# A change to a kernel

A Trainium2 kernel in raw Bass. Each change is traced through the code before it is run; then its result is given, and at the end why.

## The inputs

From the reference program:

~~~python
D_MODEL = 1024
BATCH = 1
SEQ = 512
DEPTH = 2
DEC_BATCH = 8
DEC_SEQ = 4
PAST_LEN = 2048
PAGE_SIZE = 128
N_META = 16
BLOCK = 128
META_PAD = BLOCK - N_META
CHUNK_A = 128
CHUNK_C = 64
H_A = 4
DK_A = 128
DV_A = 128
H_B = 8
DH_B = 64
H_C = 4
DK_C = 128
DV_C = 256
GATE_RANK = 16
GATE_TAU = 16.0
SB_BIAS_INIT = -6.5
D_FF = 4 * D_MODEL
N_EVEN = (DEPTH + 1) // 2
N_ODD = DEPTH // 2
MIX_EVEN = H_A * DV_A + H_B * DH_B
MIX_ODD = H_C * DV_C
EVEN_SPLITS = (H_A * DK_A, H_A * DK_A, H_A * DV_A, H_A * DV_A, H_A, H_A, H_B * DH_B, H_B * DH_B, H_B * DH_B)
ODD_SPLITS = (H_C * DK_C, H_C * DK_C, H_C * DV_C, H_C * DV_C, GATE_RANK)
EVEN_IN = sum(EVEN_SPLITS)
ODD_IN = sum(ODD_SPLITS)
EPS = 1e-6
kernel_name = "hybrid_mlstm_stickbreak_gla_decode_step"
f32 = jnp.float32
_drawn_inputs = setup_inputs
def setup_inputs(seed: int = 0) -> dict:
    key = jax.random.key(seed)
    ks = jax.random.split(key, 24)
    n_pages = PAST_LEN // PAGE_SIZE
    n_pool = (DEC_BATCH * n_pages * 5) // 4
    nrm = jax.random.normal
    page_table = jax.random.permutation(ks[8], n_pool)[:DEC_BATCH * n_pages].reshape(DEC_BATCH, n_pages).astype(jnp.int32)
    b_gate_even = jnp.concatenate([0.1 * nrm(ks[12], (N_EVEN, H_A)), 3.0 + 0.1 * nrm(ks[13], (N_EVEN, H_A))], axis=-1)
    return {
        "x_prompt": nrm(ks[0], (BATCH, SEQ, D_MODEL), f32),
        "x_sample": nrm(ks[1], (DEC_BATCH, DEC_SEQ, D_MODEL), f32),
        "cache_sb_k": nrm(ks[2], (N_EVEN, n_pool, PAGE_SIZE, H_B, DH_B), f32),
        "cache_sb_v": nrm(ks[3], (N_EVEN, n_pool, PAGE_SIZE, H_B, DH_B), f32),
        "state_mlstm_c": nrm(ks[4], (N_EVEN, DEC_BATCH, H_A, DK_A, DV_A), f32),
        "state_mlstm_n": nrm(ks[5], (N_EVEN, DEC_BATCH, H_A, DK_A), f32),
        "state_mlstm_m": nrm(ks[6], (N_EVEN, DEC_BATCH, H_A), f32),
        "state_gla_s": 0.1 * nrm(ks[7], (N_ODD, DEC_BATCH, H_C, DK_C, DV_C), f32),
        "page_table": page_table,
        "meta_tokens": nrm(ks[9], (N_META, D_MODEL), f32),
        "norm_gains": 1.0 + 0.02 * nrm(ks[10], (DEPTH, 4, D_MODEL), f32),
        "w_in_even": nrm(ks[11], (N_EVEN, D_MODEL, EVEN_IN), f32) * D_MODEL ** -0.5,
        "b_gate_even": b_gate_even,
        "b_sb_even": SB_BIAS_INIT + 0.3 * nrm(ks[23], (N_EVEN, H_B), f32),
        "g_head_even": 1.0 + 0.02 * nrm(ks[14], (N_EVEN, H_A * DV_A), f32),
        "w_out_even": nrm(ks[15], (N_EVEN, MIX_EVEN, D_MODEL), f32) * MIX_EVEN ** -0.5,
        "w_in_odd": nrm(ks[16], (N_ODD, D_MODEL, ODD_IN), f32) * D_MODEL ** -0.5,
        "w_gate_up_odd": nrm(ks[17], (N_ODD, GATE_RANK, H_C * DK_C), f32) * GATE_RANK ** -0.5,
        "b_gate_up_odd": 0.1 * nrm(ks[18], (N_ODD, H_C * DK_C), f32),
        "g_head_odd": 1.0 + 0.02 * nrm(ks[19], (N_ODD, H_C * DV_C), f32),
        "w_out_odd": nrm(ks[20], (N_ODD, MIX_ODD, D_MODEL), f32) * MIX_ODD ** -0.5,
        "w_up": nrm(ks[21], (DEPTH, D_MODEL, D_FF), f32) * D_MODEL ** -0.5,
        "w_down": nrm(ks[22], (DEPTH, D_FF, D_MODEL), f32) * D_FF ** -0.5,
    }
def setup_inputs(seed=0):
    import zlib
    import numpy as np
    out = dict(_drawn_inputs(seed))
    spreads = {}
    factors = {}
    for name, (base, spread) in spreads.items():
        noise = np.random.default_rng([zlib.crc32(name.encode()), seed]).standard_normal(out[name].shape)
        drawn = base * np.exp(spread * noise) if base else spread * noise
        out[name] = __import__('jax').numpy.asarray(drawn.astype(out[name].dtype))
    for name, factor in factors.items():
        out[name] = (out[name] * factor).astype(out[name].dtype)
    return out
~~~

## The kernel

This version passes the check below. Parts that the changes do not touch are left out, as marked.

~~~python
from contextlib import ExitStack
import numpy as np
import concourse.bass as bass
from concourse import mybir
D = 1024
P = 128
KB = D // P
SEQ, N_META, DEC_B, DEC_T = 512, 16, 8, 4
N_SAMP = DEC_B * DEC_T
N_TOK = SEQ + N_SAMP + N_META
HALF = N_TOK // 2
N_TILE = SEQ // P
SAMP0, META0 = SEQ, SEQ + N_SAMP
T4 = N_SAMP + N_META
H_A, H_B, H_C = 4, 8, 4
# ... lines 16 to 25 left out
SLAB = SLAB_TILES * P
MLP_GROUPS = D_FF // 512
S_EVEN, S_OUT, S_MLP, S_ODD = 14, 4, 4 * MLP_GROUPS, 12
SLAB0 = {"even": 0, "out0": 14, "mlp0": 18, "odd": 50, "out1": 62, "mlp1": 66}
# ... lines 30 to 34 left out
C_END = C_QRY + DEC_T
def constants():
# ... lines 37 to 42 left out
    grp = np.where(i[:T4] < N_SAMP, i[:T4] // DEC_T, DEC_B)
# ... lines 44 to 46 left out
    for h in range(H_A):
        c[h, C_SEL + h * P:C_SEL + (h + 1) * P] = 1
    c[:N_SAMP, C_SEQM:C_SEQM + DEC_B] = (i[:N_SAMP, None] // DEC_T) == np.arange(DEC_B)[None, :]
    c[:N_SAMP, C_NEWM:C_NEWM + N_SAMP] = same[:N_SAMP, :N_SAMP] & (i[:N_SAMP, None] < i[None, :N_SAMP])
    c[:, C_HEAD:C_HEAD + H_B] = (i[:, None] % (H_B * DEC_T) // DEC_T) == np.arange(H_B)[None, :]
    c[:, C_QRY:C_QRY + DEC_T] = (i[:, None] % DEC_T) == np.arange(DEC_T)[None, :]
    return c
def reset_row():
    r = np.ones((P, N_TOK), np.float32)
    r[:, 0:SEQ:P] = 0
    r[:, SAMP0:META0:DEC_T] = 0
    r[:, META0] = 0
    return r
def level_masks(n, decode, levels):
    i = np.arange(n)
    out = np.zeros((n, len(levels), n), np.int32)
    for a, w in enumerate(levels):
        m = i[:, None] == i[None, :]
        if w:
            m = (i[:, None] // (2 * w) == i[None, :] // (2 * w)) & (i[:, None] % (2 * w) < w) & (i[None, :] % (2 * w) >= w)
            if 2 * w > DEC_T:
# ... lines 68 to 70 left out
class Own:
    def __init__(self, eng, sem):
        self.eng, self.sem, self.n, self.loop, self.per = eng, sem, 0, 0, 0
    def link(self, ins):
        self.n += 1
        ins.then_inc(self.sem, 1)
        self.eng.wait_ge(self.sem, self.loop + self.n)
    def start(self, i, per):
        self.loop, self.per, self.n0 = i * per, per, self.n
    def end(self, trips):
        assert self.n - self.n0 == self.per, f"steps per iteration: {self.n - self.n0}"
        self.n, self.loop = self.n0 + trips * self.per, 0
def build(nc, x, weights, w_gate, w_gdn, w_gup, k_cache, v_cache, pages, c_in, gla_in, m_in, gains, g_even, g_odd,
          b_gate, b_gup, b_sb, b_sbrow, b_sbcol, const, reset, masks, masks4,
          y_out, kv_out, c_prompt, c_sample, m_prompt, m_sample, s_prompt, s_sample):
# ... lines 86 to 88 left out
    with ctx:
        sbuf0 = (nc.sbuf_base + 63) // 64 * 64
        def at(name, off, shape, dt=f32):
            return nc.alloc_sbuf_tensor_at(name, shape, dt, offset=sbuf0 + off)
        def sem(name):
            return ctx.enter_context(nc.semaphore(name))
        ROW = N_TOK * 4
        o_hT = 0
        o_M = o_hT + KB * ROW
        o_xn = o_M + 24 * ROW
        o_raw = o_xn + KB * ROW
        o_hi = o_raw + 2 * SLAB * 4
        o_lo = o_hi + 2 * SLAB * 4
        o_pj = o_lo + 2 * SLAB * 4
        o_c = o_pj + N_EVEN_BLK * ROW
        o_s = o_c + (C_END * 4 + 31) // 32 * 32
        hT = at("hT", o_hT, [P, KB, N_TOK])
        xhi = at("xhi", o_M, [P, KB, N_TOK], f32r)
        xlo = at("xlo", o_M + KB * ROW, [P, KB, N_TOK], f32r)
        dhi = at("dhi", o_M + 16 * ROW, [P, 4, N_TOK], f32r)
        dlo = at("dlo", o_M + 20 * ROW, [P, 4, N_TOK], f32r)
        xn = at("xn", o_xn, [P, KB, N_TOK])
# ... lines 111 to 113 left out
        pj = at("pj", o_pj, [P, N_EVEN_BLK, N_TOK])
        relu = at("relu", o_pj + 24 * ROW, [P, 2, HALF])
        rsq = at("rsq", o_pj + 25 * ROW, [P, 2, HALF])
        rstd = at("rstd", o_pj + 26 * ROW, [P, 2, HALF])
        cst = at("cst", o_c, [P, C_END])
        gn = at("gn", o_s, [P, 2, 4, KB])
        gev = at("gev", o_s + 256, [P, H_A])
# ... lines 121 to 124 left out
        bg = at("bg", o_s + 512, [H_A, 2])
        nbf = at("nbf", o_s + 544, [H_A, 1])
# ... lines 127 to 130 left out
        mst = at("mst", o_s + 1152, [H_A, DEC_B])
        grow = at("grow", o_s + 1184, [H_A, 2, N_TOK])
        assert sbuf0 + o_s + 1184 + 2 * ROW <= nc.sbuf_usable_end
        ident = cst[:, C_ID:C_ID + P]
        ones = cst[:, C_ONE:C_ONE + P]
        after = cst[:, C_U:C_U + P]
# ... lines 137 to 147 stand in the diff
        den = at("den", o, [P, 5]); o += 32
        rec = at("rec", o, [P, 5]); o += 32
        ssq = at("ssq", o, [P, 5]); o += 32
        rs5 = at("rs5", o, [P, 5]); o += 32
        selh = at("selh", o, [H_A, P]); o += 512
        qkv = at("qkv", o, [P, 3, N_TOK]); o += 3 * ROW
        kw = at("kw", o, [P, 5, P]); o += 2560
        vx = at("vx", o, [P, 5, P + 1]); o += 2624
        dec = at("dec", o, [P, N_TOK]); o += ROW
        sT = at("sT", o, [P, N_TOK]); o += ROW
        Cs = at("Cs", o, [P, 5, P + 1]); o += 2624
        qm = at("qm", o, [P, 288]); o += 1152
        hx = at("hx", o, [P, 5, P + 1]); o += 2624
# ... lines 161 to 175 stand in the diff
        spn = at("spn", o, [N_SAMP, 256]); o += 1024
        assert o <= o_xn
        o = o_raw
        zg = at("zg", o, [P, N_PAGES, ROWN]); o += 2048
        lg = at("lg", o, [P, 2, N_PAGES, ROWN]); o += 4096
        osn = at("osn", o, [P, 256]); o += 1024
        qs = at("qs", o, [P, 4, 40]); o += 640
        assert o <= o_raw + SLAB * 4
        o = o_pj + 4 * ROW
        WZ = 1280
        WA = WZ + SEQ + N_META
        z = at("z", o, [P, WA]); o += 4 * WA
        lz = at("lz", o, [P, WA]); o += 4 * WA
        sp = at("sp", o, [P, WA]); o += 4 * WA
# ... lines 190 to 209 stand in the diff
            v_tr v_ev r_a r_e c0ld m_a m_sq d_q d_z d_sp d_A d_w d_o d_zs d_l d_t d_e a_x a_x2 a_e b_x wgl gd_ps gd_ok g_lg g_nb g_a g_l g_ex g_E g_el g_x g_p g_c grst h_cp h_tr h_kv h_kvs h_S h_t4 h_s0 h_rs h_y h_yt h_mix h_a h_sg h_o h_q h_b sst sfree
            """.split()
        S = {n: sem(n) for n in NAMES}
        def expv(act, out, in_, **k):
            return act.activation(out, in_, ACT.Exp, **k)
        RAW = [sem("raw0"), sem("raw1")]
        CREDIT = 16
        def load_pairs(sp_, first, last):
            with sp_.Fori(first // 2, last // 2) as i:
                for par in range(2):
                    sp_.wait_ge(S["lo"], i * 2 + (par + 1))
                    sp_.dma_start(raw[:, par], weights[bass.ds(i * 2 + par, 1), :, :, :]
                                  .rearrange("a p t c -> (a p) t c")).then_inc(RAW[par], 16)
        def split_hi(act, half_s, par):
            act.wait_ge(RAW[par], half_s * 16 + 16)
            act.activation(whi[:, par], raw[:, par], ACT.Copy).then_inc(S["hi"], 1)
        def split_lo(dve, half_s, par):
            dve.wait_ge(S["hi"], half_s * 2 + (par + 1))
            dve.tensor_tensor(wlo[:, par], raw[:, par], whi[:, par].bitcast(f32), ALU.subtract).then_inc(S["lo"], 1)
        def product(pe, out, par, t, hi, lo, first, last):
            pe.matmul(out, whi[:, par, t, :], hi, start=first, stop=False)
            pe.matmul(out, whi[:, par, t, :], lo, start=False, stop=False)
            return pe.matmul(out, wlo[:, par, t, :], hi, start=False, stop=last)
        NS = {"even": S_EVEN, "out0": S_OUT, "odd": S_ODD, "out1": S_OUT}
        PJ0 = {"even": 0, "out0": S_EVEN, "odd": S_EVEN + S_OUT, "out1": S_EVEN + S_OUT + S_ODD}
        COLS = [slice(0, HALF), slice(HALF, N_TOK)]
        def proj_pe(pe, name):
            s0, n0 = SLAB0[name], PJ0[name]
            with pe.Fori(0, NS[name] // 2) as i:
                for par in range(2):
                    pe.wait_ge(S["lo"], i * 2 + (s0 + par + 3))
                    for f in range(2):
                        for h in range(2):
                            bank = 4 * par + 2 * f + h
                            pe.wait_ge(S[("pj_act", "pj_dve")[h]], i * 4 + (2 * n0 + 2 * par + f + 1 + CREDIT - 4))
                            for k in range(KB):
# ... lines 246 to 270 stand in the diff
            eng.wait_ge(S["pj_dve"], n)
        def mlp_pe(pe, L):
            s0, d0, u0 = SLAB0[f"mlp{L}"], 128 * L + CREDIT, 64 * L
            with pe.Fori(0, MLP_GROUPS) as g:
                for par in range(2):
                    pe.wait_ge(S["lo"], g * 4 + (s0 + par + 3))
                    for f in range(2):
                        for h in range(2):
# ... lines 279 to 283 left out
                            mm.then_inc(S["up_done"], 1)
                for par in range(2):
                    pe.wait_ge(S["lo"], g * 4 + (s0 + par + 5))
                    for h in range(2):
                        if par == 0:
                            pe.wait_ge(S["u_lo"], g * 8 + (u0 + 9 + h))
                        for d in range(4):
# ... lines 291 to 298 left out
                            mm.then_inc(S["dn_done"], 1)
        def mlp_act(act, L):
            s0, d0, u0 = SLAB0[f"mlp{L}"], 128 * L + CREDIT, 64 * L
            def group(g, last=False):
                for par in range(2):
                    if par == 0:
                        act.wait_ge(S["dn_done"], g * 16 + d0)
                    else:
                        act.wait_ge(S["up_done"], g * 8 + (u0 + 4))
                    split_hi(act, g * 2 + (s0 + par + 1) // 2, 1 - par)
                    for f in range(2):
                        for h in range(2):
                            j = 4 * par + 2 * f + h
                            act.wait_ge(S["up_done"], g * 8 + (u0 + j + 1))
# ... lines 313 to 316 left out
                act.wait_ge(S["up_done"], g * 8 + (u0 + 8))
                split_hi(act, g * 2 + (s0 + 2) // 2, 1)
                if not last:
                    act.wait_ge(S["dn_done"], g * 16 + (d0 + 8))
                    split_hi(act, g * 2 + (s0 + 4) // 2, 0)
            with act.Fori(0, MLP_GROUPS - L) as g:
# ... lines 323 to 325 left out
        def mlp_dve(dve, L):
            s0, d0, u0 = SLAB0[f"mlp{L}"], 128 * L + CREDIT, 64 * L
            own.link(dve.memset(pj[:, 0:8, :], 0.0))
            def group(g, last=False):
# ... lines 330 to 340 left out
                for par in range(2):
                    if par == 1 and not last:
                        split_lo(dve, g * 2 + (s0 + 4) // 2, 0)
                    for h in range(2):
                        for d in range(4):
                            dve.wait_ge(S["dn_done"], g * 16 + (d0 + 8 * par + 4 * h + d + 1))
                            y = pj[:, 4 * par + d, COLS[h]]
                            dve.tensor_tensor(y, ps[:, 4 * h + d, 0:HALF], y, ALU.add).then_inc(S["d_dve"], 1)
            with dve.Fori(0, MLP_GROUPS - L) as g:
# ... lines 350 to 388 left out
        def split_x(dve, q):
            for h in range(2):
                dve.wait_ge(S["n_hi"], 2 * q + h + 1)
                dve.tensor_tensor(xlo[:, :, COLS[h]], xn[:, :, COLS[h]], xhi[:, :, COLS[h]].bitcast(f32), ALU.subtract)\
                   .then_inc(S["n_lo"], 1)
        def postnorm_dve(dve, n, L, g):
            for h in range(2):
# ... lines 396 to 400 left out
                dve.tensor_tensor(hT[:, :, COLS[h]], hT[:, :, COLS[h]], xn[:, :, COLS[h]], ALU.add).then_inc(S["n_h"], 1)
# ... lines 402 to 404 left out
        def split_mix_dve(dve, q, parts):
            for j, (src, dst) in enumerate(parts):
                dve.wait_ge(S["n_hi"], 2 * q + j + 1)
                dve.tensor_tensor(xlo[:, dst:dst + 4, :], pj[:, src:src + 4, :], xhi[:, dst:dst + 4, :].bitcast(f32),
                                  ALU.subtract).then_inc(S["n_lo"], 1)
        def gates_pe(pe):
            pe.wait_ge(S["n_xn"], 2)
            pe.wait_ge(S["cld"], 16 * N_CONST)
# ... lines 413 to 415 left out
            mm.then_inc(S["gate"], 1)
            pe.wait_ge(S["gate_ev"], 4)
        def gates_act(act):
            act.wait_ge(S["gate"], 1)
            act.wait_ge(S["rows1"], 1)
            for h in range(2):
                act.activation(grow[:, 0, COLS[h]], ps[0:H_A, 4 + h, 0:HALF], ACT.Identity, bias=bg[:, 0:1])\
                   .then_inc(S["gate_ev"], 1)
# ... lines 424 to 430 stand in the diff
                act.activation(t, src, fn, **kw_).then_inc(S["r_a"], 1)
                act.wait_ge(S["r_a"], k + 1)
            act.wait_ge(S["rows2"], 1)
            for r in (R_W, R_WK, R_T):
                act.activation(rows[:, r, :], rows[:, r, :], ACT.Exp, scale=-1.0 if r == R_T else 1.0)\
                   .then_inc(S["r_e"], 1)
        def rows_dve(dve):
# ... lines 438 to 455 stand in the diff
            own.link(dve.tensor_copy(rows[:, R_M, SAMP0:META0].rearrange("p (s t) -> p s t", t=DEC_T), ext[:, 2, :, 1:5]))
            own.link(dve.tensor_tensor(R(R_RM), R(R_B), R(R_M), ALU.subtract))
            own.link(dve.tensor_tensor(R(R_A), gi, R(R_B), ALU.subtract))
            own.link(dve.memset(rows[:, R_W, META0:N_TOK], 0.0))
            own.link(dve.tensor_copy(rows[:, R_W, 0:P], rows[:, R_M, N_TOK - 1:N_TOK].to_broadcast([H_A, P])))
            chunk = lambda r, a, b: rows[:, r, a:b].rearrange("p (c t) -> p c t", t=P)
            own.link(dve.tensor_copy(chunk(R_W, P, SEQ), chunk(R_M, 0, SEQ - P)[:, :, P - 1:P].to_broadcast([H_A, 3, P])))
            samp = lambda r: rows[:, r, SAMP0:META0].rearrange("p (s t) -> p s t", t=DEC_T)
            own.link(dve.tensor_copy(samp(R_W), ext[:, 2, :, 0:1].to_broadcast([H_A, DEC_B, DEC_T])))
            own.link(dve.tensor_tensor(R(R_W), R(R_W), R(R_RM), ALU.add))
            own.link(dve.tensor_copy(chunk(R_WK, 0, SEQ), chunk(R_RM, 0, SEQ)[:, :, P - 1:P].to_broadcast([H_A, 4, P])))
            own.link(dve.tensor_copy(samp(R_WK), samp(R_RM)[:, :, DEC_T - 1:DEC_T].to_broadcast([H_A, DEC_B, DEC_T])))
# ... lines 468 to 473 stand in the diff
            own.link(dve.tensor_copy(gts[0:T4, 4, :], ps[0:T4, 0, 64:80]))
            own.link(dve.memset(hx[:, :, :], 1.0))
            own.link(dve.memset(hn[:, :, :], 0.0))
            own.link(dve.memset(qm[:, :], 0.0))
# ... lines 478 to 483 stand in the diff
                for q, r in enumerate((R_W, R_A, R_WK, R_T)):
                    mm = pe.transpose(ps[0:n, 0, 16 * c + 4 * q:16 * c + 4 * q + 4], rows[:, r, P * c:P * c + n],
                                      ident[0:H_A, 0:H_A])
            mm.then_inc(S["gt"], 1)
        W_, A_, WK_, EM_ = range(4)
        P1 = P + 1
        def mlstm_dve(dve):
            dve.wait_ge(S["c0ld"], 16)
            with dve.Fori(0, H_A) as i:
# ... lines 493 to 497 left out
                dve.tensor_copy(selh[:, :], cst[0:H_A, bass.ds(i * P + C_SEL, P)])
# ... lines 499 to 501 left out
                dve.tensor_copy(qm[:, :].rearrange("p (s c) -> p s c", c=36)[:, :, 0:4],
                                qkv[:, 0, SAMP0:META0].rearrange("p (s t) -> p s t", t=DEC_T)).then_inc(S["m_cp"], 1)
# ... lines 504 to 510 left out
                dve.tensor_tensor(kwm[:, :, :], kw[0:N_SAMP, 4:5, :].to_broadcast([N_SAMP, DEC_B, P]),
                                  cst[0:N_SAMP, C_SEQM:C_SEQM + DEC_B].rearrange("p (s o) -> p s o", o=1)
                                  .to_broadcast([N_SAMP, DEC_B, P]), ALU.mult).then_inc(S["m_kv"], 1)
# ... lines 514 to 517 left out
                dve.tensor_tensor(sT[:, 0:SEQ], ps[:, 5, :], dec[:, 0:SEQ], ALU.mult)
                dve.tensor_tensor(sT[0:T4, SEQ:N_TOK], ps[0:T4, 6, 0:T4], dec[0:T4, SEQ:N_TOK], ALU.mult)\
# ... lines 520 to 522 left out
                for c in range(4):
                    kv = ps[:, 0, (c + 1) * P1:(c + 2) * P1] if c < 2 else ps[:, 1, (c - 2) * P1:(c - 1) * P1]
                    own.link(dve.scalar_tensor_tensor(Cs[:, c + 1, :], Cs[:, c, :], wdh[:, c:c + 1], kv, ALU.mult, ALU.add))
                dve.tensor_copy(cfin[:, bass.ds(i, 1), :], Cs[:, 4:5, :]).then_inc(S["m_C"], 1)
# ... lines 527 to 531 left out
                own.link(dve.scalar_tensor_tensor(hx[0:N_SAMP, 4, :], ps[0:N_SAMP, 7, 0:P1], gh[0:N_SAMP, 4, W_:W_ + 1],
                                                  hx[0:N_SAMP, 4, :], ALU.mult, ALU.add))
                for s in range(DEC_B):
                    kv = ps[:, 2 + s // 3, (s % 3) * P1:(s % 3 + 1) * P1]
                    st = c0[:, bass.ds(i, 1), s, :].rearrange("p a n -> p (a n)")
                    own.link(dve.scalar_tensor_tensor(st, st, wdh[:, 4 + s:5 + s], kv, ALU.mult, ALU.add))
                for c in range(4):
                    it = ps[:, 0, c * P1:(c + 1) * P1] if c < 3 else ps[:, 1, 0:P1]
                    own.link(dve.scalar_tensor_tensor(hx[:, c, :], it, gh[:, c, W_:W_ + 1], hx[:, c, :], ALU.mult, ALU.add))
# ... lines 541 to 552 left out
                dve.scalar_tensor_tensor(pj[:, bass.ds(i, 1), 0:SEQ].rearrange("p a n -> p (a n)"), ps[:, 7, :],
                                         ghc[:, 0:1], so[:, 0:SEQ],
                                         ALU.mult, ALU.mult)
                own.link(dve.scalar_tensor_tensor(pj[:, bass.ds(i, 1), SEQ:N_TOK].rearrange("p a n -> p (a n)"), ps[:, 2, 0:T4],
                                                  ghc[:, 0:1], so[:, SEQ:N_TOK], ALU.mult, ALU.mult))
                own.end(H_A)
        def mlstm_act(act):
            with act.Fori(0, H_A) as i:
# ... lines 561 to 569 left out
                act.activation(dec[0:T4, SEQ:N_TOK], ps[0:T4, 4, 0:T4], ACT.Exp, bias=gh[0:T4, 4, A_:A_ + 1])\
# ... lines 571 to 579 left out
        def mlstm_pe(pe):
            with pe.Fori(0, H_A) as i:
# ... lines 582 to 589 left out
                pe.matmul(ps[:, 3, :], selh[:, :], rows[:, R_RM, 0:SEQ], start=True, stop=False)
                for c in range(4):
                    pe.matmul(ps[:, 3, c * P:(c + 1) * P], ident, cst[:, C_NEG:C_NEG + P], start=False, stop=c == 3)
                pe.matmul(ps[0:T4, 4, 0:T4], selh[:, 0:T4], rows[:, R_RM, SEQ:N_TOK], start=True, stop=False)
                pe.matmul(ps[0:T4, 4, 0:T4], ident[0:T4, 0:T4], cst[0:T4, C_NEG4:C_NEG4 + T4], start=False, stop=True)
                pe.matmul(ps[:, 4, 64:68], selh[:, :], rows[:, R_W, P - 1:SEQ:P], start=True, stop=True)
                pe.matmul(ps[:, 4, 68:76], selh[:, :], rows[:, R_W, SAMP0 + DEC_T - 1:META0:DEC_T], start=True, stop=True)\
# ... lines 597 to 600 left out
                for s in range(DEC_B):
                    mm = pe.matmul(ps[0:N_SAMP, 7, 0:P1], qm[:, N_SAMP * s:N_SAMP * (s + 1)],
# ... lines 603 to 628 left out
        def new_pe(pe):
# ... lines 630 to 636 left out
            pe.matmul(ps[0:N_SAMP, 5, 0:256], after[0:N_SAMP, 0:N_SAMP], spn[:, :], start=True, stop=True).then_inc(S["d_A"], 1)
# ... lines 638 to 653 left out
        def new_dve(dve):
# ... lines 655 to 680 left out
            dve.tensor_tensor(zn[:, :], zn[:, :], ps[0:N_SAMP, 5, 0:256], ALU.subtract).then_inc(S["d_t"], 1)
# ... lines 682 to 690 left out
        def load_group(sp_, cache, buf, ready, used, i, u, g):
            if buf is vbuf:
                sp_.wait_ge(S[used], i * 8 + (4 * u + g + 1))
                sp_.sem_inc(S["v_turn"], 1)
            for a in range(PG):
                at_ = u * N_PAGES + N_PAGES - 1 - (4 * a + g)
                page = sp_.value_load(ptab[0:1, bass.ds(i * (2 * N_PAGES) + at_, 1)], min_val=0, max_val=N_POOL - 1)
                if a == 0 and buf is kbuf:
                    sp_.wait_ge(S[used], i * 8 + (4 * u + g + 1))
# ... lines 700 to 756 left out
        def page_z_dve(dve, i, u):
# ... lines 758 to 766 left out
            dve.tensor_tensor_scan(f2(ssg), f2(smk), f2(sg), 0.0, ALU.mult, ALU.add).then_inc(S["b_sp"], 1)
# ... lines 768 to 784 left out
        WID = [SEQ - P * k for k in range(4)]
        ZB = [(0, 0), (1, 0), (2, 0), (2, 256)]
        META = slice(WZ, WZ + SEQ)
        METAQ = slice(WZ + SEQ, WA)
# ... lines 789 to 798 left out
        def values_pe(pe, i, u):
# ... lines 800 to 803 left out
            pe.transpose(ps[0:N_META, 7, 384:512], vF[:, META0:N_TOK], ident).then_inc(S["v_tr"], 1)
# ... lines 805 to 808 left out
        def pz_pe(pe, i, u):
# ... lines 810 to 814 left out
            for k in range(4):
                b, c = ZB[k]
                pe.matmul(ps[:, b, c:c + WID[k]], kP[:, P * k:P * k + P], qz[:, j, P * k:SEQ], start=True, stop=True)
            pe.matmul(ps[0:N_META, 3, 0:SEQ], kP[:, META0:N_TOK], qz[:, j, 0:SEQ], start=True, stop=True)
            pe.matmul(ps[0:N_META, 1, 384:400], kP[:, META0:N_TOK], qz[:, j, META0:N_TOK], start=True, stop=True)\
# ... lines 820 to 842 left out
        def psp_dve(dve, i, j):
            dve.wait_ge(S["a_l"], i * 2 + (j + 1))
            for r, c in FULL:
                own.link(dve.scalar_tensor_tensor(sp[r, c], z[r, c], 0.0, lz[r, c], ALU.max, ALU.add))
                own.link(dve.scalar_tensor_tensor(z[r, c], z[r, c], 0.0, lz[r, c], ALU.min, ALU.subtract))
            diag_mask(dve, sp).then_inc(S["a_sp"], 1)
        def suffixes_pe(pe, i, j):
# ... lines 850 to 856 left out
            pe.matmul(ps[0:N_META, 3, 0:SEQ], after[0:N_META, 0:N_META], sp[0:N_META, META], start=True, stop=False)
            for l in range(4):
                pe.matmul(ps[0:N_META, 3, P * l:SEQ], ones[:, 0:N_META], sp[:, KOFF[l]:KOFF[l] + WID[l]],
# ... lines 860 to 877 left out
        def pv_prompt_pe(pe, i, j):
# ... lines 879 to 883 left out
            for k in range(4):
                mm = pe.matmul(ps[:, 4, P * k:SEQ], vP[:, k, :], lz[:, KOFF[k]:KOFF[k] + WID[k]], start=False, stop=k == 3)
            mm.then_inc(S["a_v"], 1)
        def pout_dve(dve, i, j):
# ... lines 888 to 890 left out
            dve.tensor_scalar(blk[:, 0:SEQ], ps[r, 4, :], 1.0, None, ALU.mult)
            dve.tensor_scalar(blk[:, META0:N_TOK], ps[r, 7, 64:64 + N_META], 1.0, None, ALU.mult).then_inc(S["a_o"], 1)
        def turns(eng, step, own_steps=None):
            with eng.Fori(0, 3) as i:
# ... lines 895 to 898 left out
                if own_steps:
                    own.end(3)
            for u in range(2):
                step(3, u, u == 1)
# ... lines 903 to 909 stand in the diff
                    load_k(sp_, i, u + 1, g)
            turns(sp_, step)
        def load_values(pool):
            with pool.Fori(0, DEC_B // 2) as i:
# ... lines 914 to 935 left out
        def attn_act(act):
            def step(i, u, last):
                page_exp(act, i, u)
                if not last:
                    page_z_act(act, i, u + 1)
                pexp_act(act, i, u)
                if not last:
# ... lines 943 to 948 stand in the diff
            psoft_act(act, 0, 0)
            turns(act, step)
        def attn_dve(dve):
            def step(i, u, last):
# ... lines 953 to 964 left out
                if u == 1 and not last:
                    values_dve(dve, i, u + 1)
                if not last:
                    psp_dve(dve, i, u + 1)
# ... lines 969 to 974 stand in the diff
            own.link(dve.memset(smk[:, :, 0:1], 0.0))
            page_z_dve(dve, 0, 0)
            values_dve(dve, 0, 0)
            psp_dve(dve, 0, 0)
            turns(dve, step, 10)
        LEVELS = [64, 32, 16, 8, 4, 2, 1, 0]
        X = [at("X0", o_M, [P, H_C, N_TOK]), at("X1", o_M + 4 * ROW, [P, H_C, N_TOK])]
        E = at("E", o_M + 8 * ROW, [P, H_C, N_TOK])
        cum = at("cum", o_M + 12 * ROW, [P, H_C, N_TOK])
        o = o_M + 16 * ROW
# ... lines 985 to 990 left out
        assert o <= o_xn
        o = o_M + 8 * ROW
# ... lines 993 to 1001 left out
        assert o <= o_M + 16 * ROW
        o = o_pj
        gq = at("gq", o, [P, N_TOK]); o += ROW
        gk = at("gk", o, [P, N_TOK]); o += ROW
        gv = at("gv", o, [P, 2, N_TOK]); o += 2 * ROW
        sr = at("sr", o, [P, 2, N_TOK]); o += 2 * ROW
        gkm = at("gkm", o, [N_SAMP, DEC_B, P]); o += 4096
        assert o <= o_pj + 8 * ROW
        on = at("on", o_pj + 24 * ROW, [P, 5, DV_C])
        rst = at("rst", o_pj + 24 * ROW, [P, N_TOK])
        wgd = at("wgd", o_pj + 27 * ROW, [P, KB, 16])
        wgu = at("wgu", o_s + 1184, [16, H_C * P])
        gd = at("gd", o_s + 1184 + 2048, [16, N_TOK])
        s0b = at("s0b", o_xn, [P, 2, DEC_B, DV_C])
# ... lines 1016 to 1030 left out
        def lgate_pe(pe):
            pj_all(pe, "odd")
# ... lines 1033 to 1036 left out
        def lgate_act(act):
            pj_all(act, "odd")
# ... lines 1039 to 1047 left out
            for l, w in enumerate(LEVELS[:-1]):
                act.wait_ge(S["g_ex"], l + 1)
                e = E[:, :, 0:SEQ] if w > 8 else E[:, :, :]
# ... lines 1051 to 1055 left out
            for a, b, c in ((0, 4, cum[:, :, P - 1:SEQ:P]), (4, 12, cum[:, :, SAMP0 + DEC_T - 1:META0:DEC_T]),
                            (12, 13, cum[:, :, N_TOK - 1:N_TOK])):
                act.activation(el[:, :, a:b], c, ACT.Exp, scale=-1.0 / TAU).then_inc(S["g_el"], 1)
        def level_exp_dve(dve, l):
            w = LEVELS[l]
            if w > 8:
                v = lambda a: a[:, :, 0:SEQ].rearrange("p h (b c) -> p h b c", c=2 * w)
                lo, hi, ref = (slice(0, w), slice(w, 2 * w), slice(w - 1, w))
                sl = lambda a, r: v(a)[:, :, :, r]
                shape = [P, H_C, SEQ // (2 * w), w]
            else:
                v = lambda a: flat(a).rearrange("p (b c) -> p b c", c=2 * w)
                lo, hi, ref = (slice(0, w), slice(w, 2 * w), slice(w - 1, w))
# ... lines 1069 to 1073 left out
            dve.tensor_tensor(sl(E[:, :, :], lo), sl(cum[:, :, :], lo), r, ALU.subtract)
            dve.tensor_tensor(sl(E[:, :, :], hi), r, sl(cum[:, :, :], hi), ALU.subtract).then_inc(S["g_ex"], 1)
            def scale():
# ... lines 1077 to 1081 left out
                dve.tensor_tensor(sl(x[:, :, :], lo), sl(k, lo), sl(E[:, :, :], lo), ALU.mult)
                dve.tensor_tensor(sl(x[:, :, :], hi), sl(q, hi), sl(E[:, :, :], hi), ALU.mult).then_inc(S["g_x"], 1)
# ... lines 1084 to 1143 left out
        def gla_dve(dve):
            with dve.Fori(0, H_C // 2) as i:
                own.start(i, 20)
                for j in range(2):
# ... lines 1148 to 1156 left out
                    dve.tensor_copy(gqm[:, :].rearrange("p (s c) -> p s c", c=52)[:, :, 0:4],
                                    gq[:, SAMP0:META0].rearrange("p (s t) -> p s t", t=DEC_T)).then_inc(S["h_cp"], 1)
# ... lines 1159 to 1164 left out
                    dve.tensor_tensor(gkm[:, :, :], KT[0:N_SAMP, 4:5, :].to_broadcast([N_SAMP, DEC_B, P]),
                                      cst[0:N_SAMP, C_SEQM:C_SEQM + DEC_B].rearrange("p (s o) -> p s o", o=1)
                                      .to_broadcast([N_SAMP, DEC_B, P]), ALU.mult).then_inc(S["h_kv"], 1)
                    dve.wait_ge(S["h_kvs"], n)
                    own.link(dve.tensor_copy(Ss[:, 0, :], ps[:, 4, 0:DV_C]))
                    for c in range(4):
                        b, o_ = divmod(c + 1, 2)
                        own.link(dve.scalar_tensor_tensor(Ss[:, c + 1, :], Ss[:, c, :], elh[:, c:c + 1],
                                                          ps[:, 4 + b, o_ * DV_C:(o_ + 1) * DV_C], ALU.mult, ALU.add))
                    dve.tensor_copy(sfin[:, bass.ds(hd, 1), :], Ss[:, 4:5, :]).then_inc(S["h_S"], 1)
                    dve.wait_ge(S["h_t4"], n)
                    for s in range(DEC_B):
                        b, o_ = SKV[s]
                        ins = dve.scalar_tensor_tensor(s0b[:, j, s, :], s0b[:, j, s, :], elh[:, 4 + s:5 + s],
                                                       ps[:, b, o_:o_ + DV_C], ALU.mult, ALU.add)
# ... lines 1180 to 1189 left out
                    for b in range(2):
                        blk = one_(pj[:, bass.ds(i * 4 + (VC + 2 * j + b), 1), :])
                        own.link(dve.scalar_tensor_tensor(blk[:, 0:SEQ], ps[:, 6 + b, :], gos[:, b:b + 1], sr[:, b, 0:SEQ],
                                                 ALU.mult, ALU.mult))
                        ins = dve.scalar_tensor_tensor(blk[:, SEQ:N_TOK], ps[:, 0, T4 * b:T4 * b + T4], gos[:, b:b + 1],
                                                       sr[:, b, SEQ:N_TOK], ALU.mult, ALU.mult)
# ... lines 1196 to 1199 left out
        def gla_act(act):
            with act.Fori(0, H_C // 2) as i:
# ... lines 1202 to 1219 left out
        def gla_pe(pe):
            with pe.Fori(0, H_C // 2) as i:
                for j in range(2):
# ... lines 1223 to 1236 left out
                    for s in range(DEC_B):
                        b, o_ = SKV[s]
                        pe.matmul(ps[:, b, o_:o_ + DV_C], gkm[:, s, :], VT[0:N_SAMP, 4, :], start=True, stop=True)
                    pe.matmul(ps[:, 4, 0:DV_C], KT[N_SAMP:T4, 4, :], VT[N_SAMP:T4, 4, :], start=True, stop=True)
# ... lines 1241 to 1245 left out
                    for s in range(DEC_B):
                        mm = pe.matmul(ps[0:T4, 1, 0:DV_C], gqm[:, T4 * s:T4 * s + T4], s0b[:, j, s, :], start=False,
                                       stop=s == DEC_B - 1)
# ... lines 1249 to 1266 left out
        def _(sp_):
            for half in range(2):
                sp_.dma_start(hT[:, 4 * half:4 * half + 4, :], x[:, 4 * half:4 * half + 4, :]).then_inc(S["xld"], 16)
            for dst, src in ((cst[:, :], const), (gn[:, :, :, :], gains), (gev[:, :], g_even), (god[:, :], g_odd),
                             (bgu[:, :], b_gup), (bsb[:, :], b_sb), (bsr[:, :], b_sbrow), (bcol[:, :], b_sbcol), (bg[:, :], b_gate),
                             (ptab[:, :], pages), (mst[:, :], m_in), (wg[:, :, :], w_gate)):
                sp_.dma_start(dst, src).then_inc(S["cld"], 16)
            load_pairs(sp_, 0, SLAB0["out0"] + 2)
            sp_.wait_ge(S["cld"], 16 * N_CONST)
            sp_.wait_ge(S["pj_done"], 4 * S_EVEN + CREDIT)
            load_keys(sp_)
            sp_.wait_ge(S["b_ev"], 9)
            load_pairs(sp_, SLAB0["out0"] + 2, N_SLABS)
# ... lines 1280 to 1300 stand in the diff
            pool.dma_start(wgd[:, :, :], w_gdn).then_inc(S["wgl"], 16)
            pool.dma_start(wgu[:, :], w_gup).then_inc(S["wgl"], 16)
            pool.wait_ge(S["pj_done"], 4 * (PJ0["odd"] + S_ODD) + CREDIT)
            pool.dma_start(rst[:, :], reset).then_inc(S["grst"], 16)
            pool.dma_start(gmk[:, :, :], masks).then_inc(S["grst"], 16)
# ... lines 1306 to 1316 left out
            pool.sem_inc(S["sfree"], 1)
# ... lines 1318 to 1320 left out
        def _(pe):
            for name, n in (("lo", 2), ("pj_done", CREDIT), ("pj_act", CREDIT), ("pj_dve", CREDIT), ("dn_done", CREDIT),
                            ("d_dve", CREDIT), ("u_lo", 2), ("k_used", 4), ("v_used", 4), ("b_ev", 1),
                            ("a_o", 1)):
                pe.sem_inc(S[name], n)
            pe.wait_ge(S["cld"], 16 * N_CONST)
            norm_pe(pe, 0)
            gates_pe(pe)
            pe.wait_ge(S["n_lo"], 2)
            proj_pe(pe, "even")
# ... lines 1331 to 1334 left out
            pe.wait_ge(S["n_lo"], 4)
# ... lines 1336 to 1338 left out
            pe.wait_ge(S["n_lo"], 6)
# ... lines 1340 to 1343 left out
            pe.wait_ge(S["n_lo"], 8)
# ... lines 1345 to 1348 left out
            pe.wait_ge(S["n_lo"], 10)
# ... lines 1350 to 1352 left out
            pe.wait_ge(S["n_lo"], 12)
            mlp_pe(pe, 1)
            norm_pe(pe, 7)
        @block.scalar
        def _(act):
            act.preload_act_table_set("natural_log_exp_and_others")
# ... lines 1359 to 1366 stand in the diff
            act.wait_ge(S["a_o"], 9)
            act.wait_ge(S["b_ev"], 9)
            split_mix_act(act, 1, ((0, 0), (QB, 4)))
            proj_act(act, "out0")
            pj_all(act, "out0")
# ... lines 1372 to 1378 left out
            proj_act(act, "odd")
# ... lines 1380 to 1384 left out
            proj_act(act, "out1")
            pj_all(act, "out1")
# ... lines 1387 to 1392 left out
        def _(dve):
            nonlocal own
            own = Own(dve, S["dve"])
            dve.memset(one[:, :], 1.0)
            dve.memset(eps[:, :], EPS)
            dve.wait_ge(S["cld"], 16 * N_CONST)
# ... lines 1399 to 1409 stand in the diff
            proj_dve(dve, "out0")
            postnorm_dve(dve, 1, 0, 1)
            prenorm_dve(dve, 2, 0, 2, 2)
            mlp_dve(dve, 0)
            postnorm_dve(dve, 3, 0, 3)
            prenorm_dve(dve, 4, 1, 0, 3)
            proj_dve(dve, "odd")
# ... lines 1417 to 1419 left out
            proj_dve(dve, "out1")
# ... lines 1421 to 1424 left out
_INS = ["x", "weights", "w_gate", "w_gdn", "w_gup", "k_cache", "v_cache", "pages", "c_in", "gla_in", "m_in", "gains",
        "g_even", "g_odd", "b_gate", "b_gup", "b_sb", "b_sbrow", "b_sbcol",
        "const", "reset", "masks", "masks4"]
_OUTS = [(P, KB, N_TOK), (P, 8, N_TOK), (P, H_A, P + 1), (P, H_A, DEC_B, P + 1), (H_A, 1), (H_A, DEC_B),
         (H_C, P, DV_C), (H_C, P, DEC_B, DV_C)]
def lay_out(i):
# ... lines 1431 to 1441 left out
    ga = 4 * H_A * P
    tok = np.concatenate([i["x_prompt"][0], i["x_sample"].reshape(N_SAMP, D), i["meta_tokens"]])
    stream = np.concatenate([slabs(np.concatenate([we[:, :ga], we[:, ga + 2 * H_A:]], axis=1)), slabs(i["w_out_even"][0]),
# ... lines 1445 to 1447 left out
    gates[:, :, 0:H_A] = we[:, ga:ga + H_A].reshape(KB, P, H_A).transpose(1, 0, 2)
    gates[:, :, 32:32 + H_A] = we[:, ga + H_A:ga + 2 * H_A].reshape(KB, P, H_A).transpose(1, 0, 2)
    n_pool = i["cache_sb_k"].shape[1]
    return {
# ... lines 1452 to 1465 left out
        "b_gate": np_(i["b_gate_even"][0].reshape(2, H_A).T),
        "b_gup": col(i["b_gate_up_odd"][0]),
        "b_sb": np_(np.broadcast_to(i["b_sb_even"][0], (P, H_B))),
        "b_sbrow": np_(np.broadcast_to(np.repeat(i["b_sb_even"][0], DEC_T), (P, 32))),
        "b_sbcol": np_(np.tile(np.repeat(i["b_sb_even"][0], DEC_T), 4)[:, None]),
        "const": constants(),
        "reset": reset_row(),
        "masks": level_masks(P, np.zeros(P, int), (64, 32, 16, 8, 4, 2, 1, 0)),
        "masks4": level_masks(T4, (np.arange(T4) < N_SAMP).astype(int), (8, 4, 2, 1, 0)),
    }
def kernel(**inputs):
# ... lines 1477 to 1490 left out
    rows = lambda a: a.transpose(2, 1, 0).reshape(N_TOK, -1)
    y, k, v = rows(y), rows(kv[:, 0:4]), rows(kv[:, 4:8])
    prompt = lambda a: np.concatenate([a[META0:], a[:SEQ]]).reshape(1, 1, N_META + SEQ, H_B, DH_B)
    samp = lambda a: a[SAMP0:META0].reshape(1, DEC_B, DEC_T, H_B, DH_B)
    cp, cs = cp.transpose(1, 0, 2), cs.transpose(2, 1, 0, 3)
    out = (y[:SEQ].reshape(1, SEQ, D), y[SAMP0:META0].reshape(DEC_B, DEC_T, D), prompt(k), prompt(v),
           cp[None, None, :, :, :P], cp[None, None, :, :, P], mp.reshape(1, 1, H_A), sp[None, None],
           samp(k), samp(v), cs[None, :, :, :, :P], cs[None, :, :, :, P], ms.T[None], ss.transpose(2, 0, 1, 3)[None])
    return tuple(np.ascontiguousarray(o) for o in out)
~~~

## The check

Each version is built for the chip and then run in the instruction-level simulator with its race detector on. The run must end, and the outputs must be finite and agree with the reference within bounds. A version can fail by a data race, a semaphore race, a deadlock, NaN or inf, wrong values, a read of memory that it has not written, or a refusal by the build. The simulator fills memory that was never written with NaN and refuses most reads of bytes that still belong to an earlier tile.

## Change 1, to the kernel above

~~~diff
--- before.py
+++ after.py
@@ -137,11 +137,13 @@
         strict = cst[:, C_SBM:C_SBM + P]
         ps = ctx.enter_context(nc.psum_tensor("ps", [P, 8, 512], f32))
         wg = at("wg", o_pj, [P, KB, 40])
-        rows = at("rows", o_M, [H_A, 9, N_TOK])
-        R_RST, R_LF, R_B, R_M, R_RM, R_W, R_A, R_WK, R_T = range(9)
+        rows = at("rows", o_xn, [H_A, 8, N_TOK])
+        R_B, R_M, R_RM, R_W, R_A, R_WK, R_T, R_RST = range(8)
+        cfin = at("cfin", o_xn + R_RST * ROW, [P, H_A, P + 1])
+        c0 = at("c0", o_M, [P, H_A, DEC_B, P + 1])
         o = o_M + 9 * ROW
         gts = at("gts", o, [P, 5, 16]); o += 320
-        ext = at("ext", o, [H_A, 3, DEC_B, 5]); o += 512
+        ext = at("ext", o_pj + 27 * ROW, [H_A, 3, DEC_B, 5])
         gh = at("gh", o, [P, 5, 4]); o += 96
         wdh = at("wdh", o, [P, 12]); o += 64
         ghc = at("ghc", o, [P, 1]); o += 32
@@ -161,15 +163,15 @@
         hn = at("hn", o, [P, 5, P]); o += 2560
         kwm = at("kwm", o, [N_SAMP, DEC_B, P]); o += 4096
         so = at("so", o_s + 1184, [P, N_TOK])
-        cfin = at("cfin", o, [P, H_A, P + 1]); o += 2080
         assert o <= o_xn
-        c0 = at("c0", o_xn, [P, H_A, DEC_B, P + 1])
         PG = N_PAGES // 4
         GB = PG * 4 * P * 4
         ROWN = 4 * DEC_B
+        o_V = o_M + H_A * DEC_B * (P + 1) * 4
         kbuf = [at(f"kbuf{g}", (o_hi + GB, o_lo + GB, o_M, o_M + GB)[g], [P, PG, 4, P]) for g in range(4)]
-        vbuf = [at(f"vbuf{g}", o_M + (2 + g) * GB, [P, PG, 4 * P]) for g in range(4)]
-        o = o_M + 6 * GB
+        vbuf = [at(f"vbuf{g}", o_V + g * GB, [P, PG, 4 * P]) for g in range(4)]
+        assert 2 * GB <= o_V - o_M
+        o = o_V + 4 * GB
         qbd = at("qbd", o, [P, 4, DEC_B, 8]); o += 1024
         zn = at("zn", o, [N_SAMP, 256]); o += 1024
         ln_ = at("ln_", o, [N_SAMP, 256]); o += 1024
@@ -190,20 +192,21 @@
         qz = at("qz", o, [P, 2, N_TOK]); o += 2 * ROW
         assert o <= o_pj + 16 * ROW
         o = o_xn
+        vnew = at("vnew", o, [N_SAMP, 4, P])
+        outm = at("outm", o, [P, 4 * P]); o += 2048
         kP = at("kP", o, [P, N_TOK]); o += ROW
         vF = at("vF", o, [P, N_TOK]); o += ROW
         vP = at("vP", o, [P, 5, P]); o += 2560
-        vnew = at("vnew", o, [N_SAMP, 4, P])
-        outm = at("outm", o, [P, 4 * P]); o += 2048
-        zr = at("zr", o, [P, PG * P]); o += 2048
         sg = at("sg", o, [P, ROWN, 1 + N_PAGES]); o += 2176
         ssg = at("ssg", o, [P, ROWN, 1 + N_PAGES]); o += 2176
         smk = at("smk", o, [P, ROWN, 1 + N_PAGES]); o += 2176
         bh = at("bh", o, [P, 2]); o += 32
+        assert o <= o_xn + R_RST * ROW
+        zr = at("zr", o, [P, PG * P]); o += 2048
         assert o <= o_raw
         KOFF = [0, 512, 896, 1152]
         own = None
-        NAMES = """scr_free mout xld cld out hi lo used pj_done pj_act pj_dve gate gate_ev up_done dn_done
+        NAMES = """rout mout xld cld out hi lo used pj_done pj_act pj_dve gate gate_ev up_done dn_done
             u_act u_hi u_lo d_dve n_sq n_ss n_rs n_xn n_hi n_lo n_h dve act rst rows1 rows2 gt gts_ok
             m_cp m_tr m_bc m_qk m_si m_kv m_qm m_D m_so m_S m_kvs m_in m_C m_it m_hn m_rs m_y m_yt m_end
             a_in a_q a_z a_l a_sp a_A a_t a_w a_v a_o b_pt k_used v_used v_turn b_z b_zr b_q b_om b_o b_l b_sp b_A b_t b_w b_pv b_ev
@@ -246,25 +249,36 @@
                                 mm = product(pe, ps[:, bank, 0:HALF], par, f * KB + k, xhi[:, k, COLS[h]],
                                              xlo[:, k, COLS[h]], k == 0, k == KB - 1)
                             mm.then_inc(S["pj_done"], 1)
-        def proj_act(act, name):
+        def proj_turns(eng, name, turn, beside):
+            if beside:
+                turn(0, beside)
+            with eng.Fori(1 if beside else 0, NS[name] // 2) as i:
+                turn(i, None)
+        def proj_act(act, name, beside=None):
             s0, n0 = SLAB0[name], PJ0[name]
-            with act.Fori(0, NS[name] // 2) as i:
+            def turn(i, beside):
                 for par in range(2):
                     act.wait_ge(S["pj_done"], i * 8 + (4 * (n0 + par) + CREDIT))
                     split_hi(act, i + (s0 + par + 1) // 2, 1 - par)
+                    if beside and par == 0:
+                        beside(act)
                     for f in range(2):
                         act.wait_ge(S["pj_done"], i * 8 + (4 * (n0 + par) + 2 * f + 1 + CREDIT))
                         act.activation(pj[:, bass.ds(i * 4 + (2 * par + f), 1), COLS[0]], ps[:, 4 * par + 2 * f, 0:HALF],
                                        ACT.Copy).then_inc(S["pj_act"], 1)
-        def proj_dve(dve, name):
+            proj_turns(act, name, turn, beside)
+        def proj_dve(dve, name, beside=None):
             s0, n0 = SLAB0[name], PJ0[name]
-            with dve.Fori(0, NS[name] // 2) as i:
+            def turn(i, beside):
                 for par in range(2):
                     split_lo(dve, i + (s0 + par + 1) // 2, 1 - par)
+                    if beside and par == 0:
+                        beside(dve)
                     for f in range(2):
                         dve.wait_ge(S["pj_done"], i * 8 + (4 * (n0 + par) + 2 * f + 2 + CREDIT))
                         dve.tensor_copy(pj[:, bass.ds(i * 4 + (2 * par + f), 1), COLS[1]],
                                         ps[:, 4 * par + 2 * f + 1, 0:HALF]).then_inc(S["pj_dve"], 1)
+            proj_turns(dve, name, turn, beside)
         def pj_all(eng, name):
             n = 2 * (PJ0[name] + NS[name]) + CREDIT
             eng.wait_ge(S["pj_act"], n)
@@ -424,7 +438,8 @@
                 act.activation(grow[:, 1, COLS[h]], ps[32:32 + H_A, 4 + h, 0:HALF], ACT.Identity, bias=nbf[:, 0:1], scale=-1.0)\
                    .then_inc(S["gate_ev"], 1)
         def rows_act(act):
-            pj_all(act, "even")
+            act.wait_ge(S["n_lo"], 2)
+            act.wait_ge(S["gate_ev"], 4)
             t = rows[:, R_T, :]
             for k, (src, fn, kw_) in enumerate(((grow[:, 1, :], ACT.Abs, {}), (t, ACT.Exp, {"scale": -1.0}),
                                                 (t, ACT.Ln, {"bias": one[0:H_A, 0:1]}))):
@@ -438,18 +453,19 @@
             R = lambda k: rows[:, k, :]
             dve.wait_ge(S["r_a"], 3)
             dve.wait_ge(S["rst"], 16)
-            own.link(dve.scalar_tensor_tensor(R(R_LF), grow[:, 1, :], 0.0, R(R_T), ALU.max, ALU.add))
-            own.link(dve.tensor_scalar(R(R_LF), R(R_LF), -1.0, None, ALU.mult))
-            own.link(dve.tensor_tensor_scan(R(R_B), R(R_RST), R(R_LF), 0.0, ALU.mult, ALU.add))
+            lf = grow[:, 1, :]
+            own.link(dve.scalar_tensor_tensor(lf, lf, 0.0, R(R_T), ALU.max, ALU.add))
+            own.link(dve.tensor_scalar(lf, lf, -1.0, None, ALU.mult))
+            own.link(dve.tensor_tensor_scan(R(R_B), R(R_RST), lf, 0.0, ALU.mult, ALU.add))
             gi = grow[:, 0, :]
-            own.link(dve.tensor_tensor_scan(rows[:, R_M, META0:N_TOK], rows[:, R_LF, META0:N_TOK], gi[:, META0:N_TOK],
+            own.link(dve.tensor_tensor_scan(rows[:, R_M, META0:N_TOK], lf[:, META0:N_TOK], gi[:, META0:N_TOK],
                                             0.0, ALU.add, ALU.max))
-            own.link(dve.tensor_tensor_scan(rows[:, R_M, 0:SEQ], rows[:, R_LF, 0:SEQ], gi[:, 0:SEQ],
+            own.link(dve.tensor_tensor_scan(rows[:, R_M, 0:SEQ], lf[:, 0:SEQ], gi[:, 0:SEQ],
                                             rows[:, R_M, N_TOK - 1:N_TOK], ALU.add, ALU.max))
             dve.memset(ext[:, 0], NEG)
             own.link(dve.tensor_copy(ext[:, 1, :, 0:1], mst[:, :].rearrange("p (s o) -> p s o", o=1)))
             own.link(dve.tensor_copy(ext[:, 0, :, 1:5],
-                                     rows[:, R_LF, SAMP0:META0].rearrange("p (s t) -> p s t", t=DEC_T)))
+                                     lf[:, SAMP0:META0].rearrange("p (s t) -> p s t", t=DEC_T)))
             own.link(dve.tensor_copy(ext[:, 1, :, 1:5], gi[:, SAMP0:META0].rearrange("p (s t) -> p s t", t=DEC_T)))
             own.link(dve.tensor_tensor_scan(ext[:, 2].rearrange("p s t -> p (s t)"), ext[:, 0].rearrange("p s t -> p (s t)"),
                                             ext[:, 1].rearrange("p s t -> p (s t)"), 0.0, ALU.add, ALU.max))
@@ -468,6 +484,8 @@
             own.link(dve.tensor_copy(rows[:, R_WK, META0:N_TOK], rows[:, R_RM, N_TOK - 1:N_TOK].to_broadcast([H_A, N_META])))
             own.link(dve.tensor_tensor(R(R_WK), R(R_WK), R(R_A), ALU.add))
             dve.tensor_copy(R(R_T), R(R_M)).then_inc(S["rows2"], 1)
+        def cols_dve(dve):
+            pj_all(dve, "even")
             own.link(dve.memset(gts[:, :, :], 1.0))
             dve.wait_ge(S["gt"], 1)
             dve.tensor_copy(gts[:, 0:4, :], ps[:, 0, 0:64].rearrange("p (c q) -> p c q", q=16))
@@ -478,6 +496,7 @@
             own.link(dve.tensor_copy(mst[:, :], rows[:, R_M, SAMP0 + DEC_T - 1:META0:DEC_T]))
             dve.sem_inc(S["gts_ok"], 1)
         def rows_pe(pe):
+            pj_all(pe, "even")
             pe.wait_ge(S["r_e"], 3)
             for c in range(5):
                 n = P if c < 4 else T4
@@ -903,7 +922,7 @@
         def load_keys(sp_):
             for g in range(4):
                 if g == 2:
-                    sp_.wait_ge(S["scr_free"], 1)
+                    sp_.wait_ge(S["mout"], 32)
                 load_k(sp_, 0, 0, g)
             def step(i, u, last):
                 for g in range(4 if not last else 0):
@@ -943,6 +962,7 @@
                     pz_act(act, i, u + 1)
                     page_act(act, i, u + 1)
                     psoft_act(act, i, u + 1)
+            act.wait_ge(S["mout"], 32)
             page_z_act(act, 0, 0)
             pz_act(act, 0, 0)
             page_act(act, 0, 0)
@@ -969,6 +989,7 @@
             dve.memset(qz[:, :, :], 0.0)
             own.link(dve.memset(qs[:, :, :], 0.0))
             qs_dve(dve, 0, 0)
+            dve.wait_ge(S["rout"], 32)
             pair_dve(dve, 0, 0)
             dve.memset(sg[:, :, 0:1], 0.0)
             own.link(dve.memset(smk[:, :, :], 1.0))
@@ -1280,21 +1301,21 @@
             sp_.wait_ge(S["out"], 16 * N_OUT)
         @block.gpsimd
         def _(pool):
+            pool.wait_ge(S["gate"], 1)
+            pool.wait_ge(S["n_lo"], 2)
+            pool.dma_start(rows[:, R_RST, :], reset[0:H_A, :]).then_inc(S["rst"], 16)
             pool.wait_ge(S["pj_done"], 4 * S_EVEN + CREDIT)
-            pool.dma_start(rows[:, R_RST, :], reset[0:H_A, :]).then_inc(S["rst"], 16)
             pool.dma_start(c0[:, :, :, :], c_in).then_inc(S["c0ld"], 16)
             pool.wait_ge(S["pj_act"], 2 * S_EVEN + CREDIT)
             pool.wait_ge(S["pj_dve"], 2 * S_EVEN + CREDIT)
             for b in range(2):
                 pool.dma_start(kv_out[:, 4 * b:4 * b + 4, :], pj[:, KBB + 4 * b:KBB + 4 * b + 4, :]).then_inc(S["out"], 16)
             pool.wait_ge(S["gts_ok"], 1)
-            pool.dma_start(m_prompt, rows[:, R_M, SEQ - 1:SEQ]).then_inc(S["mout"], 16)
-            pool.dma_start(m_sample, mst[:, :]).then_inc(S["mout"], 16)
+            pool.dma_start(m_prompt, rows[:, R_M, SEQ - 1:SEQ]).then_inc(S["rout"], 16)
+            pool.dma_start(m_sample, mst[:, :]).then_inc(S["rout"], 16)
             pool.wait_ge(S["m_end"], 1)
             pool.dma_start(c_prompt, cfin[:, :, :]).then_inc(S["mout"], 16)
             pool.dma_start(c_sample, c0[:, :, :, :]).then_inc(S["mout"], 16)
-            pool.wait_ge(S["mout"], 64)
-            pool.sem_inc(S["scr_free"], 2)
             pool.wait_ge(S["cld"], 16 * N_CONST)
             load_values(pool)
             pool.wait_ge(S["n_h"], 2)
@@ -1359,8 +1380,7 @@
             act.wait_ge(S["xld"], 32)
             norm_act(act, 0, hT, split=0, first=True)
             gates_act(act)
-            proj_act(act, "even")
-            rows_act(act)
+            proj_act(act, "even", beside=rows_act)
             mlstm_act(act)
             new_act(act)
             attn_act(act)
@@ -1399,11 +1419,10 @@
             dve.tensor_scalar(nbf[:, :], bg[:, 1:2], -1.0, None, ALU.mult).then_inc(S["rows1"], 1)
             split_lo(dve, 0, 0)
             prenorm_dve(dve, 0, 0, 0, 0)
-            proj_dve(dve, "even")
-            rows_dve(dve)
+            proj_dve(dve, "even", beside=rows_dve)
+            cols_dve(dve)
             mlstm_dve(dve)
             dve.sem_inc(S["m_end"], 1)
-            dve.wait_ge(S["scr_free"], 2)
             new_dve(dve)
             attn_dve(dve)
             split_mix_dve(dve, 1, ((0, 0), (QB, 4)))
~~~

### Trace

1. The hunks, in order.
- `rows` moves from `o_M` to `o_xn` with 8 rows. `R_LF` goes and `R_RST` becomes row 7, where `cfin` is overlaid. `c0` moves to `o_M`, and `ext` to pj block 27.
- `cfin` and `c0` leave their old places. `vbuf` starts at `o_V`, just after `c0`.
- `vnew`/`outm` become first in `o_xn`, and `zr` last.
- `scr_free` is renamed `rout` in the name list.
- `proj_act`/`proj_dve` peel turn 0 and call `beside` after the first split.
- `rows_act` waits `n_lo` and `gate_ev` in place of `pj_all`.
- `rows_dve` uses `lf = grow[:, 1, :]`. Its tail becomes `cols_dve`, which begins with `pj_all`. `rows_pe` gets `pj_all`.
- `load_keys` and `attn_act` wait `mout` 32; `attn_dve` waits `rout` 32.
- Pool loads the reset row early, counts the m outputs on `rout`, and drops `mout` 64 and `scr_free`.
- The DVE wait on `scr_free` goes.

2. Space. ROW = 2240.
- `rows` is 8*2240 = 17920, exactly `KB * ROW`.
- `cfin` is 4*129*4 = 2064 within row 7, at 15680..17744.
- `c0` is 4*8*129*4 = 16512, below `o_M + 9*ROW` = 20160, where `gts` starts.
- The mlstm scratch then runs to `kwm` at 46656..50752, under 53760.
- With 16 pages PG = 4 and GB = 8192, so `2 * GB` = 16384 <= 16512. `vbuf` ends at 49280; `qbd`, `zn`, `ln_`, `spn` add 4096, giving 53376 <= 53760.
- In `o_xn`: outm to 2048, kP 4288, vF 6528, vP 9088, sg 11264, ssg 13440, smk 15616, bh 15648. The assert bound is 15680, so it holds. `zr` ends at 17696, also within.

The page count is in left-out lines; 2048/128 = 16 comes from the reference.

3. Is `xn` dead when `rows` is first written? Its readers are the gate matmuls on PE, the `xhi` copy and `split_x`.
- ACT had `act.wait_ge(S["gate"], 1)` in `gates_act`, then `n_lo` 2. `split_x` itself waited for `n_hi`.
- Pool waits `gate` 1 and `n_lo` 2 before the DMA into `R_RST`.
- DVE waits `r_a` 3 and `rst` 16 before touching `rows`.

Each writer is behind all three reading engines, and projection reads `xhi`/`xlo` only.

4. Can the peeled turn deadlock? Turn 0 on ACT: `pj_done` >= 0+4*0+16, met by the CREDIT. `split_hi(act, 0, 1)` needs RAW[1] 16 and makes `hi` 2. Then `rows_act`: `n_lo` 2 comes from DVE's `prenorm_dve`, earlier in its stream; `gate_ev` 4 is its own.

DVE turn 0: `split_lo(dve, 0, 1)` waits `hi` 2, incremented before ACT enters `beside`. Then `r_a` 3 from ACT, `rst` from Pool, whose waits precede nothing circular. DVE raises `rows2`, and ACT proceeds.

PE meanwhile runs turn 0. The credit waits at f=1, par=1 are 2+1+1+12 = 16, already met, so PE fills banks 0..7 and stalls at turn 1 on 17 until evacuation starts. No cycle.

5. Do the peeled counts match? Turn 0 evacuates blocks 0..3; `Fori(1, 7)` does i = 1..6. A middle turn, i=3, waits 24+16 = 40 before its split. The last, i=6, writes blocks 24..27. ACT makes 28 increments, so `pj_act` = 44 = 2*14+16, what `pj_all` wants. `own.link` steps in turn 0 lie outside any loop with `own.loop` 0, so absolute counts hold. An integer i in `bass.ds` occurs in `turns` too, through `step(3, u, ...)`.

6. `ext` shares block 27. Blocks 24..26 hold `relu`, `rsq`, `rstd`, one ROW each, so block 27 is free before. ACT writes `COLS[0]` of block 27 at i=6, over `ext`'s 480 bytes. ACT passed `act.wait_ge(S["rows2"], 1)`, incremented by DVE after the linked reads of `ext`. The `VB` data that Pool stores arrives after that. Ordered.

7. `lf` in place of `R_LF`. ACT reads `grow[:, 1, :]` for Abs, counted by `r_a`; DVE overwrites after `r_a` 3. `scalar_tensor_tensor` gives max(lf,0)+log term, then times -1: the same arithmetic as before. Every read of `R_LF` in the printed lines is replaced. All operands start at partition 0, so the quadrant warning on two SBUF inputs is met. `so` reuses `grow` only in mlstm.

8. PSUM and scratch at the tail. Could the transposes into bank 0 meet unevacuated projection results? `rows_pe` now has `pj_all(pe, "even")`, then `r_e` 3. `gts`, `hx`, `hn`, `qm` lie in `xlo`, still read by PE during projection; `cols_dve` opens with `pj_all`, which implies all products finished. Closed.

9. `c0` load. It overwrites `xhi`; Pool waits `pj_done` 4*14+16 = 72, after the last product. `split_x`'s read is covered by Pool's earlier `n_lo` 2.

10. Removed waits: who still guards the output DMAs?
- m_prompt reads row `R_M` at byte 4284 of `o_xn`, inside `kP`. `dve.wait_ge(S["rout"], 32)` stands before `pair_dve`; 32 needs both DMAs in full, and the Trainium skill's DMA page says only the full increment means landed data. The earlier `new_dve` can touch `vnew` at 0..2048, which is `R_B`, not in flight.
- c_prompt reads `cfin`; only `zr` overlaps. Its writer is in left-out lines; the `b_zr` name and the ACT wait on `mout` 32 before `page_z_act` fit ACT as writer, but this is not printed.
- c_sample reads `c0`; `kbuf[2]`, `kbuf[3]` overlap, and SP waits `mout` 32 at g==2.
- `vbuf` begins at 16512, past `c0`, and overlaps mlstm scratch; Pool has waited `m_end`.
- `mst` is not rewritten in printed lines.

11. Can those waits hang? `mout` now receives exactly two increments of 16, both issued after `m_end`, which DVE raises before `new_dve`. `rout` follows `gts_ok`. Neither depends on ACT's or DVE's attention code. No printed line waits on `mout` 64 or `scr_free` any more.

12. Does new data overwrite rows still read by PE in mlstm? PE reads `R_RM` and `R_W` (4480..8960) for the decay banks. `vF` and `vP` are written in attention, and DVE's last mlstm steps consume PE results issued after those reads. TensorE matmuls complete in program order by the Trainium skill's TensorE page, so these reads are over.

13. Weighing. No certain fault was found. The riskiest access is `zr` over `cfin` while c_prompt is in flight, closed by `act.wait_ge(S["mout"], 32)` provided ACT is the first to write `zr`; next is `kP` over `R_M`, closed by the `rout` wait. Should it fail, a data race at one of these would be met first. The forecast is a pass.

Verdict before the run: it passes the check (chance of passing: 84 in 100).

### Result

The version passed the check.

## Why change 1 passed

A near version failed with a data race:

~~~text
RaceCondition: Single-core race (core 0)
READ(grow_75) without proper synchronization with prior op WRITE(grow_75) which is Activation instruction #11, but this READ is only synchronized with Activation instructions through #9.
Prior Instruction I-5076 : ACT Activation out=[dt.float32@grow_75_set+560:[[1120, 4], [1, 280]]] in=[dt.float32@ps_set+133120:[[4096, 4], [1, 280]], dt.float32@nbf_70_set:[[1, 4], [1, 1]], -1, 0] func=ActivationFunctionType.Identity  update:S[gate_ev]++1
[cut]
~~~

From that version to this one:

~~~diff
--- before.py
+++ after.py
@@ -440,4 +440,5 @@
         def rows_act(act):
             act.wait_ge(S["n_lo"], 2)
+            act.wait_ge(S["gate_ev"], 4)
             t = rows[:, R_T, :]
             for k, (src, fn, kw_) in enumerate(((grow[:, 1, :], ACT.Abs, {}), (t, ACT.Exp, {"scale": -1.0}),
~~~

The weakest place is the early start of `rows_act`: its Abs reads `grow[:, 1, :]`, which `gates_act` has just written on the same engine.

Before the change, `pj_all(act, "even")` stood in front. PE passes `pe.wait_ge(S["gate_ev"], 4)` before `proj_pe`, so later evacuation waits ordered ACT behind its own grow writes through PE. In the peeled turn 0 that chain is absent: `act.wait_ge(S["pj_done"], ...)` asks for 16, which the initial CREDIT supplies, and `act.wait_ge(S["n_lo"], 2)` comes from `split_x`, which is ordered after `xhi`, not after the gates.

`act.wait_ge(S["gate_ev"], 4)` restores the order: it needs all four gate activations, two per half. The near version lacks exactly this line. Its message names a read of `grow` against ACT instruction #11, an Identity with scale -1 that increments `gate_ev`, synchronized only through #9. The reader is likely the Abs.

The deciding rule comes from the message: ACT's own program order does not count as synchronization for an activation that reads what an earlier one wrote. The VectorE page of the Trainium skill measures stale same-engine reads on VectorE, and for a ScalarE accumulator output used as the next `scale`; this plain ACT pair on a chip is not run.

The trace in hindsight. Steps 4 and 7 came closest, but neither reached the deciding risk. Step 4 noted "`gate_ev` 4 is its own" only to rule out deadlock, and step 7 said "ACT reads `grow[:, 1, :]` for Abs" without asking what orders that read after the Identity writes. Step 13 ranked `zr` over `cfin` instead.

Step 8 is false: "`gts`, `hx`, `hn`, `qm` lie in `xlo`". `xlo` spans 17920..35840 from `o_M`; only `gts` (20160) is inside. `qm` (40320) and `hx` (41472) lie in `dhi`, and `hn` (44096..46656) straddles `dhi` and `dlo`. The ordering by `pj_all` still holds. Step 4 also names the wrong stall: at turn 1 PE first waits for `lo` 5, which DVE raises only after the first evacuations of turn 0, so the wait for 17 is already met by then; there is still no cycle.

Step 10's writer of `zr` rested on left-out lines; the pass reports no race there in the simulator.

To carry over. When work is moved earlier into a peeled turn, check which removed or credit-satisfied wait used to order an engine behind its own earlier writes, and that a wait which covers those writes, or an explicit drain, replaces it.
